# A change to a kernel

A Trainium2 kernel in Tile. Each change is traced through the code before it is run; then its result is given, and at the end why.

## The inputs

From the reference program:

~~~python
D_MODEL = 1024
BATCH = 1
SEQ = 1024
DEPTH = 2
DEC_BATCH = 8
DEC_SEQ = 8
PAST_LEN = 1024
PAGE_SIZE = 128
N_META = 16
N_EVEN = (DEPTH + 1) // 2
N_ODD = DEPTH // 2
D_SSM = D_MODEL // 2
SSM_GROUP = 16
N_SSM_GROUPS = D_SSM // SSM_GROUP
SSM_STATE = 64
HEAD_DIM = 64
N_Q_HEADS = (D_MODEL // 2) // HEAD_DIM
N_KV_HEADS = 2
GQ = N_Q_HEADS // N_KV_HEADS
D_Q = N_Q_HEADS * HEAD_DIM
D_KV = N_KV_HEADS * HEAD_DIM
D_IN_MIX = D_SSM + D_Q + 2 * D_KV
D_OUT_MIX = D_SSM + D_Q
WINDOW = 128
BLOCK = 128
N_BUCKETS = 32
MAX_DISTANCE = 128
CONV_DIM = D_MODEL
CONV_WIDTH = 31
D_FF = 2816
FFN_CONV_WIDTH = 3
EPS = 1e-6
NEG_INF = -1e30
kernel_name = 'hybrid_s5_swa_conformer_decode_step'
_first_inputs = setup_inputs
_narrow_inputs = setup_inputs
~~~

The reference program's inputs, by name, type and shape:

~~~text
x_prompt: float32 [1, 1024, 1024]
x_sample: float32 [8, 8, 1024]
state_ssm_re: float32 [1, 8, 32, 64]
state_ssm_im: float32 [1, 8, 32, 64]
cache_swa_k: float32 [1, 8, 128, 2, 64]
cache_swa_v: float32 [1, 8, 128, 2, 64]
state_conv: float32 [1, 8, 30, 1024]
state_ffn: float32 [2, 8, 2, 2816]
meta_tokens: float32 [16, 1024]
g_mix: float32 [2, 1024]
g_ffn: float32 [2, 1024]
g_final: float32 [1024]
w_in_mix: float32 [1, 1024, 1280]
ssm_lambda_re: float32 [1, 32, 64]
ssm_lambda_im: float32 [1, 32, 64]
ssm_log_step: float32 [1, 32]
ssm_b_re: float32 [1, 32, 64, 16]
ssm_b_im: float32 [1, 32, 64, 16]
ssm_c_re: float32 [1, 32, 16, 64]
ssm_c_im: float32 [1, 32, 16, 64]
ssm_d: float32 [1, 512]
ssm_w_glu: float32 [1, 512, 512]
ssm_b_glu: float32 [1, 512]
rel_bias: float32 [32, 8]
attn_sinks: float32 [1, 8]
w_out_mix: float32 [1, 1024, 1024]
conv_w_pw1: float32 [1, 1024, 2048]
conv_w_dw: float32 [1, 31, 1024]
conv_b_dw: float32 [1, 1024]
conv_ln_g: float32 [1, 1024]
conv_ln_b: float32 [1, 1024]
conv_w_pw2: float32 [1, 1024, 1024]
ffn_w_up: float32 [2, 1024, 5632]
ffn_w_conv: float32 [2, 3, 2816]
ffn_b_conv: float32 [2, 2816]
ffn_w_down: float32 [2, 2816, 1024]
~~~

## The kernel

This version passes the check below. Parts that the changes do not touch are left out, as marked.

~~~python
import math
from contextlib import ExitStack
import numpy as np
import concourse.bass as bass
import concourse.tile as tile
from concourse import mybir
from concourse._compat import with_exitstack
from concourse.masks import make_identity
F32 = mybir.dt.float32
F32R = mybir.dt.float32r
AF = mybir.ActivationFunctionType
OP = mybir.AluOpType
AX = mybir.AxisListType
PSUM = bass.MemoryType.PSUM
DRAM = bass.MemoryType.DRAM
P = 128
# ... lines 17 to 19 left out
NF = DFF // P
# ... lines 21 to 24 left out
HD = 64
# ... lines 26 to 28 left out
NEG = -1e30
INMIX = 1280
NK = 138
NKP = 130
# ... lines 33 to 38 stand in the diff
    def __init__(self, name, n, np_, col0):
# ... lines 40 to 43 left out
        self.col0 = col0
# ... lines 45 to 47 left out
        self.nk = nk
# ... lines 49 to 58 left out
class Pair:
    def __init__(self, a, b):
        self.units = [a, b]
# ... lines 62 to 67 left out
def dap(t, off, dims):
    return bass.AP(tensor=t.tensor, offset=t.offset + off, ap=dims)
class Trunk:
    def __init__(self, ctx, tc, a, o, stop=None, dbg=None):
        self.ctx, self.tc, self.nc = ctx, tc, tc.nc
        self.a, self.o = a, o
        self.A = Stream("A", 528, 528, 0)
# ... lines 75 to 81 stand in the diff
        mk = lambda name, bufs=1, **k: ctx.enter_context(
            tc.tile_pool(name=name, bufs=bufs, reuse_waits="tile", **k))
        self.dram = ctx.enter_context(tc.tile_pool(name="dram", bufs=1, space=DRAM))
        self.psu = ctx.enter_context(tc.tile_pool(name="psu", bufs=3, space=PSUM))
        self.psb = ctx.enter_context(tc.tile_pool(name="psb", bufs=2, space=PSUM))
        self.const = mk("const")
        self.xa = mk("xa")
        self.xb = mk("xb")
# ... lines 90 to 97 stand in the diff
        self.xfD = f("xfD", [P, 2 * 16 * P])
        self.eD = f("eD", [P, 2 * 16 * P])
        self.tD = f("tD", [P, 2 * 16 * 132])
        self.yD = f("yD", [512, 8 * NK])
        self.qD = f("qD", [4, P, 1104])
        self.xbD = f("xbD", [P, KT * 576])
        self.xaD = f("xaD", [P, KT * 528])
        self.bD = f("bD", [8, P, 384])
# ... lines 106 to 111 stand in the diff
    def bank(self, name="bk"):
        return self.psb.tile([P, 512], F32, tag="b", name=name)
    def xtile(self, s, k):
        return (self.xA if s is self.A else self.xB)[:, k, :]
    def actpair(self, kind, k, n, rows=P):
        hi = self.act.tile([P, 576], F32R, tag=f"{kind}{k}h", name=f"{kind}{k}h")
        lo = self.act.tile([P, 576], F32R, tag=f"{kind}{k}l", name=f"{kind}{k}l")
        return hi[:, :n], lo[:, :n]
# ... lines 120 to 130 stand in the diff
    def split(self, src, hi, lo, scale=None, first=None, then=None):
# ... lines 132 to 204 left out
    def mm(self, units):
# ... lines 206 to 214 left out
        nk = units[0].w.nk
        for k in range(nk):
            for u, act, ps in zip(units, acts, out):
# ... lines 218 to 222 left out
                for pi, (wt, xt) in enumerate(((whi, hi), (whi, lo), (wlo, hi))):
                    for ch in range(2):
                        nc.tensor.matmul(ps[:, ch, :c], wt, xt[:, ch * c:(ch + 1) * c],
                                         start=(k == 0 and pi == 0), stop=(k == nk - 1 and pi == 2))
            for u in units if len(units) == 1 else ():
# ... lines 228 to 234 stand in the diff
        for ent in list(self.bg):
            ent[2] += 0.5 * ent[1]
            while ent[2] >= 1:
                ent[2] -= 1
                try:
                    next(ent[0])
                except StopIteration:
                    self.bg.remove(ent)
                    break
    def add_bg(self, gen, rate=1.0):
        self.bg.append([gen, rate, 0.0])
# ... lines 246 to 248 left out
    def rstd(self, ssq, out):
        nc = self.nc
        n = ssq.shape[-1]
        v, y, w, t = (self.small([P, n], nm) for nm in ("v", "y", "w", "t"))
        V = nc.vector
        V.tensor_scalar(v, ssq, 1.0 / D, EPS, op0=OP.mult, op1=OP.add)
        i32 = mybir.dt.int32
        V.tensor_scalar(y.bitcast(i32), v.bitcast(i32), -0.5, 1597463007.0, op0=OP.mult, op1=OP.add)
        for c in (1.0, 0.25, 0.0625):
            V.tensor_tensor(w, y, v, op=OP.mult)
            V.scalar_tensor_tensor(t, y, c, w, op0=OP.mult, op1=OP.mult)
            V.scalar_tensor_tensor(y, t, -3.0, y, op0=OP.add, op1=OP.mult)
        V.tensor_scalar(out, y, -0.125, None, op0=OP.mult)
    def tok_sums(self, s, acc):
        nc = self.nc
        ps = self.psu.tile([P, 2, 512], F32, tag="u", name="psum_s")
# ... lines 265 to 271 left out
        ps = self.psu.tile([P, 2, 512], F32, tag="u", name="psum_r")
# ... lines 273 to 284 left out
        hf = self.t_tile(s.n, "hf")
# ... lines 286 to 299 left out
    def norm(self, s, gcol, kind, st, wait=4):
        for _ in range(wait):
# ... lines 302 to 304 left out
        for _ in range(5):
# ... lines 306 to 314 left out
    def epi_res(self, s, m, st=None):
# ... lines 316 to 325 left out
        self.ident = c.tile([P, P], F32, name="ident", tag="ident")
        self.ones = c.tile([P, P], F32, name="ones", tag="ones")
        self.onesm = c.tile([P, P], F32, name="onesm", tag="onesm")
        self.pt = c.tile([P, 512], F32, name="pt", tag="pt")
        self.hbglu = c.tile([P, 4], F32, name="hbglu", tag="hbglu")
        self.hlng = c.tile([P, 8], F32, name="hlng", tag="hlng")
        self.hlnb = c.tile([P, 8], F32, name="hlnb", tag="hlnb")
# ... lines 333 to 337 left out
    def load_x(self, s):
        nc, a = self.nc, self.a
        xp, xs, meta = a["x_prompt"][0], a["x_sample"].rearrange("b t d -> (b t) d"), a["meta_tokens"]
        kind = "a" if s is self.A else "y"
        self.xrow = []
        for t in range(5):
            for hf in range(2):
                i = 2 * t + hf
                v = self.act.tile([P, 576], F32, tag=f"{kind}{i // 2}{'hl'[i % 2]}", name="xrow")[:, :512]
                cs = slice(512 * hf, 512 * hf + 512)
                if s is self.A and t == 0:
                    nc.sync.dma_start(v[0:NMETA], meta[:, cs])
                    nc.sync.dma_start(v[NMETA:P], xp[0:P - NMETA, cs])
                elif s is self.B and t == 4:
                    nc.sync.dma_start(v[0:64], xp[960:1024, cs])
                    nc.sync.dma_start(v[64:128], xs[:, cs])
                else:
# ... lines 355 to 361 stand in the diff
            self.xA = x
        else:
            self.xB = x
        rows = self.xrow
        ssq = self.const.tile([P, 2, 5], F32, name="ssq" + s.name, tag="ssq" + s.name)
        for t, off in enumerate(s.toks):
            lo = 512 if t == 4 else off
            hi = min(off + P, s.n)
            for hf in range(2):
# ... lines 371 to 388 stand in the diff
        out = self.h0A if s is self.A else self.h0B
        for k in range(KT):
            self.make_h(s, R, self.pc["g_mix"], "a" if s is self.A else "y", k, out)
            yield
    def load_params(self):
        nc, a = self.nc, self.a
        rows = [("g_mix", 16), ("g_ffn", 16), ("g_final", 8), ("ssm_b_glu", 4), ("ssm_d", 4),
# ... lines 396 to 423 stand in the diff
        return self.xb.tile([P, KT, 576], F32, name="xB", tag="xB")
    def spill(self, s):
        t, d = (self.xA, self.xaD) if s is self.A else (self.xB, self.xbD)
# ... lines 427 to 436 left out
    def cmul(self, eng, outr, outi, ar, ai, br, bi, t, u, neg_i=False):
        eng.tensor_tensor(t, ar, br, op=OP.mult)
        eng.tensor_tensor(u, ai, bi, op=OP.mult)
        eng.tensor_tensor(outr, t, u, op=OP.subtract)
        eng.tensor_tensor(t, ar, bi, op=OP.mult)
        eng.tensor_tensor(u, ai, br, op=OP.mult)
        if neg_i:
            self.nc.vector.scalar_tensor_tensor(outi, t, -1.0, u, op0=OP.mult, op1=OP.subtract)
        else:
            eng.tensor_tensor(outi, t, u, op=OP.add)
    def exp_acc(self, out, x, n, r, q):
        V = self.nc.vector
        magic = 12582912.0
        V.tensor_scalar(n, x, 1.0 / math.log(2.0), magic, op0=OP.mult, op1=OP.add)
        V.tensor_scalar(n, n, magic, None, op0=OP.subtract)
        l1 = math.floor(math.log(2.0) * 2 ** 15) / 2 ** 15
# ... lines 453 to 469 stand in the diff
        self.mask16 = pp.tile([P, 16], F32, name="mask16", tag="mask16")
    def prep_loads2(self):
        nc, a, pp = self.nc, self.a, self.prep
        for ri, bn in enumerate(("ssm_b_re", "ssm_b_im")):
            nc.sync.dma_start(self.bt[:, ri], dap(a[bn], 0, [[16, P], [2048, 16], [1, 16]]))
        nc.sync.dma_start(self.mask16, a["c_mask16"])
        self.cns = self.prep.tile([P, 2, 4, P], F32, name="cn", tag="cn")
        for ri, cnm in enumerate(("ssm_c_re", "ssm_c_im")):
# ... lines 478 to 480 left out
        self.h0n = self.prep.tile([P, 2, P], F32, name="h0n", tag="h0n")
        nc.sync.dma_start(self.h0n[:, 0], dap(a["state_ssm_re"], 0, [[P, P], [1, P]]))
        nc.sync.dma_start(self.h0n[:, 1], dap(a["state_ssm_im"], 0, [[P, P], [1, P]]))
    def s5_prep1(self):
        nc = self.nc
# ... lines 486 to 493 stand in the diff
        pl = pp.tile([P, 20, 16], F32, name="pl", tag="pl")
# ... lines 495 to 506 stand in the diff
        for cc in (c1, c2, c3):
            V.scalar_tensor_tensor(th, nn, -cc, th, op0=OP.mult, op1=OP.add)
        lim = 3.1415925
        V.tensor_scalar(th, th, lim, -lim, op0=OP.min, op1=OP.max)
        V.scalar_tensor_tensor(t1, th, -1.0, th, op0=OP.mult, op1=OP.max)
# ... lines 512 to 584 stand in the diff
        def renorm(r, i):
            G.tensor_tensor(q1, r, r, op=OP.mult)
# ... lines 587 to 602 left out
        for _ in range(3):
# ... lines 604 to 606 left out
        w1 = tz[:, 0:256].rearrange("p (a b) -> p a b", a=16)
        w2 = tz[:, 256:512].rearrange("p (a b) -> p a b", a=16)
        ta = pp.tile([P, 2, 16, 16], F32, name="ta", tag="ta")
        tb = pp.tile([P, 2, 16, 9], F32, name="tb", tag="tb")
        for tt, base in ((ta, 0), (tb, 4)):
# ... lines 612 to 615 left out
            while n < tt.shape[3]:
                m = min(n, tt.shape[3] - n)
                bc = lambda ri: e[:, base + lvl, ri, :].unsqueeze(2).to_broadcast([P, 16, m])
                self.cmul(G, tt[:, 0, :, n:n + m], tt[:, 1, :, n:n + m], tt[:, 0, :, 0:m], tt[:, 1, :, 0:m],
# ... lines 620 to 627 stand in the diff
            x1 = self.t_tile(576, "x1").rearrange("p (g m c) -> p g m c", g=4, m=9)
# ... lines 629 to 636 left out
            V.scalar_tensor_tensor(ee[:, 1].rearrange("p g m c -> p (g m c)"),
# ... lines 638 to 644 stand in the diff
                for ri in range(2):
                    nc.tensor.matmul(ps[gi * 32:(gi + 1) * 32, 0:P], bd[:, ri, 4 * j + gi, :],
# ... lines 647 to 653 left out
            for s in range(8):
# ... lines 655 to 672 stand in the diff
                    nc.tensor.transpose(ps[:, gi * P:(gi + 1) * P],
# ... lines 674 to 690 stand in the diff
        sp = self.s5p
        SA = self.area(self.A)
# ... lines 693 to 699 stand in the diff
        m_ = lambda i: SA[:, 1 + i % 2, :512].rearrange("p (g q) -> p g q", g=4)
        x_ = lambda i: SA[:, 3 + i % 2, :4 * NKP].rearrange("p (r g k) -> p r g k", r=2, g=2)
        h_ = lambda i: SA[:, 5 + i % 2, :4 * NK].rearrange("p (r g k) -> p r g k", r=2, g=2)
# ... lines 703 to 709 stand in the diff
            nc.sync.dma_start(SA[:, 1 + i % 2, :512], dap(self.mD, 4 * i * P, [[4096, P], [1, 512]]))
            nc.sync.dma_start(flat3(e_(i)), half(self.eD, i, P))
        def stage1(i):
            u, xf, T, X = u_(i), xf_(i), t_(i), x_(i)
            pr, pi = self.bank("xr"), self.bank("xi")
            for ri, ps in ((0, pr), (1, pi)):
                for gl in range(2):
                    for g2 in range(2):
                        nc.tensor.matmul(ps[g2 * 64:(g2 + 1) * 64, gl * NK:(gl + 1) * NK],
                                         xf[:, ri, gl, g2 * 64:(g2 + 1) * 64], u[:, 2 * gl + g2, :],
                                         start=True, stop=True)
            vr = pr[:, :2 * NK].rearrange("p (g k) -> p g k", g=2)
            vi = pi[:, :2 * NK].rearrange("p (g k) -> p g k", g=2)
            co, si = T[:, 0, :, 1:NKP + 1], T[:, 1, :, 1:NKP + 1]
            t1 = self.t_tile(2 * NKP, "t1").rearrange("p (g k) -> p g k", g=2)
            t2 = self.t_tile(2 * NKP, "t2").rearrange("p (g k) -> p g k", g=2)
            V.tensor_tensor(X[:, 0], vr[:, :, :NKP], co, op=OP.mult)
            V.tensor_tensor(t2, vr[:, :, :NKP], si, op=OP.mult)
            V.tensor_tensor(X[:, 1], vi[:, :, :NKP], co, op=OP.mult)
            V.tensor_tensor(t1, vi[:, :, :NKP], si, op=OP.mult)
            nc.scalar.copy(self.xs[:, 0, 2 * i:2 * i + 2, :], vr[:, :, NKP:NK])
            nc.scalar.copy(self.xs[:, 1, 2 * i:2 * i + 2, :], vi[:, :, NKP:NK])
            V.tensor_tensor(X[:, 1], X[:, 1], t2, op=OP.subtract)
            V.tensor_tensor(X[:, 0], X[:, 0], t1, op=OP.add)
        def stage2(i):
            T, X, H = t_(i), x_(i), h_(i)
# ... lines 736 to 740 left out
            t1 = self.t_tile(2 * NKP, "d1").rearrange("p (g k) -> p g k", g=2)
# ... lines 742 to 748 stand in the diff
            V.tensor_tensor(t1, si, X[:, 1], op=OP.mult)
            V.tensor_tensor(hi, hi, t2, op=OP.add)
# ... lines 751 to 754 left out
        def stage3(i, g2, ys):
            u, m1, E, H = u_(i), m_(i), e_(i), h_(i)
            ps = self.bank("yps")
            hs = slice(64 * g2, 64 * g2 + 64)
            for gl in range(2):
                out = ps[:, gl * NK:(gl + 1) * NK]
                nc.tensor.matmul(out, m1[:, 2 * gl + g2, :], u[:, 2 * gl + g2, :], start=True, stop=False)
                nc.tensor.matmul(out, E[hs, 0, gl, :], H[hs, 0, gl, :], start=False, stop=False)
                nc.tensor.matmul(out, E[hs, 1, gl, :], H[hs, 1, gl, :], start=False, stop=True)
            nc.scalar.copy(ys.rearrange("p (l h) k -> p l h k", h=2)[:, :, g2, :],
# ... lines 765 to 790 stand in the diff
                yield
        hs = self.t_tile(256, "hs").rearrange("p (r b g) -> p r b g", r=2, b=8)
        w = self.t_tile(256, "hw").rearrange("p (r b g) -> p r b g", r=2, b=8)
        ab = lambda ri: self.a8[:, ri, :].unsqueeze(1).to_broadcast([P, 8, 16])
        xv = lambda ri: self.xs[:, ri].rearrange("p g b -> p b g")
        h0 = self.h0
        self.cmul(V, hs[:, 0], hs[:, 1], h0[:, 0], h0[:, 1], ab(0), ab(1), w[:, 0], w[:, 1])
        for ri in range(2):
# ... lines 799 to 802 left out
        ps = self.bank("sps")
        for ri in range(2):
# ... lines 805 to 809 left out
        for ri, (ps_, pp_) in enumerate((("ssm_re_s", "ssm_re_p"), ("ssm_im_s", "ssm_im_p"))):
# ... lines 811 to 822 left out
    def attn_setup(self):
# ... lines 824 to 828 left out
        self.nsink = ap.tile([P, 8], F32, name="nsink", tag="nsink")
# ... lines 830 to 836 stand in the diff
        for b in range(4):
            for kv in range(2):
# ... lines 839 to 853 left out
        for b in range(4):
            for kv in range(2):
                nc.sync.dma_start(self.bias_s[32 * b:32 * b + 32, kv, :],
                                  dap(self.bD, 4 * kv * P * 384 + 127, [[P * 384, 4], [383, 8], [1, 136]]))
    def epi_q(self, s, j):
# ... lines 859 to 865 stand in the diff
            self.nc.scalar.copy(self.kT[:, s.col0:s.col0 + s.n].rearrange("p (a b) -> p a b", a=2), ps[:, :, :s.c])
# ... lines 867 to 877 left out
        ps = self.bank("vps")
# ... lines 879 to 895 left out
        V = nc.vector
        mx = self.small([P, 4], "mx")[:nq, :nh]
        V.tensor_reduce(mx, pt, axis=AX.X, op=OP.max)
# ... lines 899 to 902 left out
        sm = self.small([P, 4], "smx")[:nq, :nh]
# ... lines 904 to 907 left out
    def softmax_fin(self, pt, nh, sm, es):
        V = self.nc.vector
        V.tensor_tensor(sm, sm, es, op=OP.add)
        V.reciprocal(sm, sm)
        for h in range(nh):
            V.tensor_scalar(pt[:, h, :], pt[:, h, :], sm[:, h:h + 1], None, op0=OP.mult)
    def attn_blocks(self, tasks, at):
        nc = self.nc
        ap = self.attn2
        V = nc.vector
        todo = [(t, kv) for t in tasks for kv in range(2)]
        qs, live = {}, {}
# ... lines 920 to 926 left out
# ... lines 927 to 944 stand in the diff
                for k, (vt, ko, m) in enumerate(vsegs):
                    ps = self.bank("tps")
                    v = ps.rearrange("p (h k) -> p h k", h=4)[:m, :, :nq]
                    for h in range(4):
                        nc.tensor.transpose(v[:, h, :], d["P"][:, h, ko:ko + m], self.ident[:nq, :nq])
                    t = ap.tile([P, 4, P], F32, name="PT", tag="PT", bufs=2)[:m, :, :nq]
# ... lines 951 to 956 stand in the diff
                q = qs[i // 2]
                pt = ap.tile([P, 4, 256], F32, name="P", tag="P", bufs=2)[:nq, :, :nk]
# ... lines 959 to 970 left out
                sm, es = self.softmax_rows(pt, nq, 4, nk, self.sink[:, sl], self.nsink[:, sl])
                live[i] = {"P": pt, "s": (sm, es)}
# ... lines 973 to 981 stand in the diff
        st["at"] = at
# ... lines 983 to 998 left out
        SB = self.area(self.B)
        at = self.attn2.tile([P, 4, 576], F32, name="at", tag="at")
        st["at"] = at
        vA, vB, vt = self.vA, self.vB, self.vsT
# ... lines 1003 to 1009 left out
        ps = self.bank("kps")
# ... lines 1011 to 1017 left out
        for nm, cch, c0 in (("swa_k_s", "cache_swa_k", P), ("swa_v_s", "cache_swa_v", 2 * P)):
# ... lines 1019 to 1059 left out
            pt = ap.tile([P, 4, 256], F32, name="P", tag="P", bufs=2).rearrange("p a b -> p (a b)")[:, :272]
# ... lines 1061 to 1082 left out
            t = ap.tile([P, 4, P], F32, name="PT", tag="PT", bufs=2)
# ... lines 1084 to 1099 left out
    def epi_u(self, s, j):
        def epi(ps):
            nc = self.nc
            kk = s.n // 8
            us = self.t_tile(s.n, "us").rearrange("p (s k) -> p s k", s=8)
            dst = us.rearrange("p s (a k) -> p a k s", a=2)
            src = ps[:, :, :s.c].rearrange("p a (k s) -> p a k s", s=8)
# ... lines 1107 to 1113 stand in the diff
        def epi(ps):
# ... lines 1115 to 1129 left out
        ys = {}
# ... lines 1131 to 1149 left out
            G = self.t_tile(600, "G")
# ... lines 1151 to 1196 left out
        st = self.fst
# ... lines 1198 to 1201 left out
        for _ in range(8):
            yield
        ps = self.bank("fps")
# ... lines 1205 to 1211 left out
        for _ in range(3):
            yield
        ps = self.bank("fps")
        fs = self.fst
        segs = ((0, 44), (44, 128), (172, 128), (300, 96))
        for i, (c0, n) in enumerate(segs):
            nc.tensor.transpose(ps[:n, i * P:(i + 1) * P], fs[:, c0:c0 + n], self.ident)
        so = self.t_tile(512, "fso")
        for i, (c0, n) in enumerate(segs):
# ... lines 1221 to 1226 left out
        items = []
# ... lines 1228 to 1271 left out
        for _ in range(8):
# ... lines 1273 to 1285 left out
        cs = self.cst
        for _ in range(8):
            yield
        for c0, n, dst in ((0, 120, 0), (120, 120, 120)):
# ... lines 1290 to 1304 left out
    def conv_bg(self, s, st, per=1):
        nc = self.nc
        V = nc.vector
# ... lines 1308 to 1330 left out
        V.tensor_tensor(acc, cv[0], cv[1], op=OP.add)
# ... lines 1332 to 1334 left out
        for _ in range(3):
# ... lines 1336 to 1353 left out
        for _ in range(4):
# ... lines 1355 to 1357 left out
        for _ in range(5):
# ... lines 1359 to 1385 left out
    def final_out(self, s, st, fast=False):
# ... lines 1387 to 1415 left out
    def build(self):
        nc, a, tc = self.nc, self.a, self.tc
        A, B = self.A, self.B
        self.pools()
        self.ctx.enter_context(tc.manual_schedule())
        items = []
        add = items.append
        bg = lambda g, r: (lambda: self.add_bg(g(), r))
        self.h0A, self.h0B = [], []
        win = a["w_in_mix"][0]
        w2 = a["conv_w_pw2"][0]
# ... lines 1427 to 1429 left out
        def start():
            self.s5p = self.right("s5p")
            self.prep = self.right("prep")
# ... lines 1433 to 1452 stand in the diff
            ks = [Unit(self.wblock(win, 0, KT, 1024), h, s, self.epi_k(s)),
                  Unit(self.wblock(win, 0, KT, 1152), h, s, self.epi_v(s))]
# ... lines 1455 to 1461 stand in the diff
            self.attn2 = tc.alloc_tile_pool(name="attn2", bufs=1, reuse_waits="tile")
# ... lines 1463 to 1473 stand in the diff
                yield
        add(bg(gelu_b, 1))
        nstA, nstB = {}, {}
# ... lines 1477 to 1556 left out
        for _ in self.final_out(B, zB, fast=True):
# ... lines 1558 to 1580 left out
    mask16 = (np.arange(P)[:, None] % 16 == np.arange(16)[None, :]).astype(np.float32)
# ... lines 1582 to 1598 left out
~~~

## The check

Each version is built for the chip and then run in the instruction-level simulator with its race detector on. The run must end, and the outputs must be finite and agree with the reference within bounds. A version can fail by a data race, a semaphore race, a deadlock, NaN or inf, wrong values, a read of memory that it has not written, or a refusal by the build. The simulator fills memory that was never written with NaN and refuses most reads of bytes that still belong to an earlier tile. Tile gives a tile its slot at its first write; tiles of one tag take their slots in the order in which the code first writes them, while other ready work may be reordered; a deadlock over slots is found when the kernel is built. The race detector takes semaphore waits and drains, with what follows from them, as order. Queue order serves between TensorE's matmuls and transposes, except in the row-tile case below; on another engine it does not order a compute instruction's write after an earlier compute instruction's read, whatever the distance. It also counts as data races, when nothing orders them, two engines on one PSUM bank and 32-partition quadrant, reads included; two matmuls from different row tiles of one tiling mode into one bank and quadrant; and two Pool instructions in which different Q7 cores both read or both write the same 16 partitions, the cores being counted from each operand's start partition. A wait on an engine's compute instruction covers its earlier compute instructions. Most reads of SBUF or PSUM bytes last written under another tensor's name are refused, padding included.

## Change 1, to the kernel above

~~~diff
--- before.py
+++ after.py
@@ -33,6 +33,7 @@
 GROUPS = (6, 6, 5, 5)
 NRAW = 4
 NSPL = 5
+NT = 5
 RA = 1.0
 RB = 1.0
 class Stream:
@@ -75,7 +76,7 @@
         self.B = Stream("B", 576, 512, 528)
         self.bg = []
         self.later = []
-        self.now = 0
+        self.now = self.nt = 0
         self.dbg = dbg or {}
     def pools(self):
         tc, ctx = self.tc, self.ctx
@@ -90,8 +91,8 @@
         self.act = mk("act")
         self.wraw = mk("wraw", NRAW)
         self.wsp = mk("wsp", NSPL)
-        self.tr = mk("tr", 5)
-        self.tiny = mk("tiny", 6)
+        self.tr = mk("tr", NT)
+        self.tiny = mk("tiny", 16)
         f = lambda name, shape: self.dram.tile(shape, F32, name=name, tag=name)
         self.uD = f("uD", [P, 32 * NK])
         self.mD = f("mD", [P, 32 * P])
@@ -106,6 +107,9 @@
     def right(self, name, bufs=1):
         return self.tc.alloc_tile_pool(name=name, bufs=bufs, side="right", reuse_waits="tile")
     def t_tile(self, cols=600, name="tt"):
+        while self.later and self.nt - self.later[0][1] > NT - 3:
+            self.tick()
+        self.nt += 1
         return self.tr.tile([P, 600], F32, tag="t", name=name)[:, :cols]
     def small(self, shape, name="sm"):
         return self.tiny.tile(shape, F32, tag="s", name=name, padded_shape=[P, 16])
@@ -120,11 +124,11 @@
     def chain(self, *stages):
         stages[0]()
         if len(stages) > 1:
-            self.later.append((self.now + 1, lambda: self.chain(*stages[1:])))
+            self.later.append((self.now + 1, self.nt, lambda: self.chain(*stages[1:])))
     def tick(self):
         self.now += 1
         while self.later and self.later[0][0] <= self.now:
-            self.later.pop(0)[1]()
+            self.later.pop(0)[2]()
     def flush(self):
         while self.later:
             self.tick()
@@ -228,7 +232,8 @@
                 for i, (k0, n) in enumerate(u.w.cuts):
                     if k == k0 + n - 1:
                         self.split_to(u.w.p0 + i + 1 + NSPL)
-            self.pump()
+            for _ in units:
+                self.pump()
         return out
     def pump(self):
         self.tick()
@@ -355,7 +360,7 @@
                     r0 = s.col0 + s.toks[t] - NMETA
                     nc.sync.dma_start(v, xp[r0:r0 + P, cs])
                 self.xrow.append(v)
-    def take_x(self, s):
+    def take_x(self, s, wait):
         nc = self.nc
         x = self.area(s)[:, :, :s.n]
         if s is self.A:
@@ -371,18 +376,18 @@
                 v = rows[2 * t + hf]
                 junk = self.t_tile(512, "junk")
                 nc.scalar.activation(junk, v, AF.Square, accum_out=ssq[:, hf, t:t + 1])
-                ps = self.bank("xps")
+                ps = self.bank("xps") if s is self.B else self.psu.tile([P, 2, 512], F32, tag="u", name="xps")[:, hf]
                 f = ps.rearrange("p (k m) -> p k m", m=P)
                 for k in range(4):
                     nc.tensor.transpose(f[:, k, :], v[:, k * P:(k + 1) * P], self.ident)
                 (nc.vector.tensor_copy if hf else nc.scalar.copy)(
                     x[:, 4 * hf:4 * hf + 4, lo:hi], f[:, :, lo - off:hi - off])
                 yield
-        sm = self.small([P, 5], "ssum")
-        nc.vector.tensor_tensor(sm, ssq[:, 0], ssq[:, 1], op=OP.add)
-        r = self.small([P, 5], "r0")
-        self.rstd(sm, r)
-        yield
+        r = self.const.tile([P, 5], F32, name="r" + s.name, tag="r" + s.name)
+        nc.vector.tensor_tensor(r, ssq[:, 0], ssq[:, 1], op=OP.add)
+        self.rstd(r, r)
+        for _ in range(wait):
+            yield
         R = self.bcast(s, r, True)
         self.spill(s)
         yield
@@ -396,28 +401,31 @@
                 ("ffn_b_conv", 44), ("conv_b_dw", 8), ("conv_ln_g", 8), ("conv_ln_b", 8),
                 ("ffn_w_conv", 132), ("conv_w_dw", 248)]
         self.pc = {}
-        st = self.t_tile(512, "pst").rearrange("p (t f) -> p t f", t=4)
+        self.tz = self.prep.tile([P, 1152], F32, name="tz", tag="tz")
+        self.pst = self.tz[:, :512].rearrange("p (t f) -> p t f", t=4)
         r = 0
-        for i, (name, n) in enumerate(rows):
+        for name, n in rows:
             self.pc[name] = r
             done = 0
             while done < n:
                 take = min(n - done, P - r % P)
-                nc.gpsimd.dma_start(st[r % P:r % P + take, r // P, :],
+                nc.gpsimd.dma_start(self.pst[r % P:r % P + take, r // P, :],
                                     dap(a[name], done * P, [[P, take], [1, P]]))
                 done += take
                 r += take
-        self.pst, self.npar = st, r
-    def take_params(self):
+        self.npar = r
+    def take_params(self, t0, t1):
         nc = self.nc
         r, pc = self.npar, self.pc
         ps = self.bank("pps")
-        for t in range(4):
+        for t in range(t0, t1):
             n = min(P, r - t * P)
             nc.tensor.transpose(ps[:, t * P:t * P + n], self.pst[:n, t, :], self.ident[:n, :n])
-        nc.vector.tensor_copy(self.pt[:, :r], ps[:, :r])
-        for t, n, w in ((self.hbglu, "ssm_b_glu", 4), (self.hlng, "conv_ln_g", 8), (self.hlnb, "conv_ln_b", 8)):
-            nc.gpsimd.tensor_scalar(t, self.pt[:, pc[n]:pc[n] + w], 0.5, None, op0=OP.mult)
+        r = min(r, t1 * P)
+        nc.vector.tensor_copy(self.pt[:, t0 * P:r], ps[:, t0 * P:r])
+        if t0 == 0:
+            for t, n, w in ((self.hbglu, "ssm_b_glu", 4), (self.hlng, "conv_ln_g", 8), (self.hlnb, "conv_ln_b", 8)):
+                nc.vector.tensor_scalar(t, self.pt[:, pc[n]:pc[n] + w], 0.5, None, op0=OP.mult)
     def area(self, s):
         if s is self.A:
             return self.xa.tile([P, KT, 552], F32, name="xA", tag="xA")
@@ -453,17 +461,19 @@
         V.scalar_tensor_tensor(r, n, -l1, x, op0=OP.mult, op1=OP.add)
         V.scalar_tensor_tensor(r, n, l1 - math.log(2.0), r, op0=OP.mult, op1=OP.add)
         V.tensor_scalar(n, n, 127.0, -126.0, op0=OP.min, op1=OP.max)
+        yield
         V.tensor_scalar(q, r, 1.0 / 5040, None, op0=OP.mult)
         for c in (1 / 720, 1 / 120, 1 / 24, 1 / 6, 0.5, 1.0):
             V.scalar_tensor_tensor(q, q, c, r, op0=OP.add, op1=OP.mult)
+        yield
         bits = n.bitcast(mybir.dt.int32)
         V.tensor_scalar(bits, n, 127.0, 8388608.0, op0=OP.add, op1=OP.mult)
         V.scalar_tensor_tensor(out, q, 1.0, n, op0=OP.add, op1=OP.mult)
     def prep_loads(self):
         nc, a, pp = self.nc, self.a, self.prep
         self.bt = pp.tile([P, 2, 16, 16], F32, name="bt", tag="bt")
-        self.prow = self.t_tile(3 * P + 2, "rows")[:16]
-        rows = self.prow
+        self.prow = pp.tile([P, 2, 4, 9, 16], F32, name="rows", tag="ee").rearrange("p a b c d -> p (a b c d)")[:16]
+        rows = self.prow[:, :3 * P + 2]
         nc.sync.dma_start(rows[:, 3 * P:], dap(a["ssm_log_step"], 0, [[2, 16], [1, 2]]))
         nc.sync.dma_start(rows[:, 0:P], dap(a["ssm_lambda_re"], 0, [[P, 16], [1, P]]))
         nc.sync.dma_start(rows[:, P:2 * P], dap(a["ssm_lambda_im"], 0, [[P, 16], [1, P]]))
@@ -486,8 +496,8 @@
         V, G = nc.vector, nc.gpsimd
         pp = self.prep
         rows = self.prow
-        G.tensor_copy(rows[:, 2 * P:3 * P].rearrange("p (g q) -> p g q", g=2),
-                      rows[:, 3 * P:].unsqueeze(2).to_broadcast([16, 2, 64]))
+        V.tensor_copy(rows[:, 2 * P:3 * P].rearrange("p (g q) -> p g q", g=2),
+                      rows[:, 3 * P:3 * P + 2].unsqueeze(2).to_broadcast([16, 2, 64]))
         ps = self.bank("psp")
         for i in range(3):
             nc.tensor.transpose(ps[:, i * 16:(i + 1) * 16], rows[:, i * P:(i + 1) * P], self.ident[:16, :16])
@@ -495,12 +505,14 @@
         self.pl = pl
         nc.scalar.copy(pl[:, 0:3].rearrange("p a b -> p (a b)"), ps[:, :48])
         lr, li, ls, dt, th, t1, t2, nn, dec, cs, sn, cre, cim, ar, ai, den = (pl[:, i, :] for i in range(16))
-        self.exp_acc(dt, ls, nn, t1, t2)
+        yield
+        yield from self.exp_acc(dt, ls, nn, t1, t2)
         V.tensor_tensor(th, li, dt, op=OP.mult)
         V.tensor_tensor(den, lr, dt, op=OP.mult)
         magic = 12582912.0
         V.tensor_scalar(nn, th, 1.0 / (2 * math.pi), magic, op0=OP.mult, op1=OP.add)
         V.tensor_scalar(nn, nn, magic, None, op0=OP.subtract)
+        yield
         c1 = 6.28125
         c2 = math.floor((2 * math.pi - c1) * 2 ** 21) / 2 ** 21
         c3 = 2 * math.pi - c1 - c2
@@ -512,73 +524,33 @@
         V.tensor_scalar(t1, t1, -1.0, math.pi / 2, op0=OP.mult, op1=OP.add)
         nc.scalar.activation(sn, th, AF.Sin)
         nc.scalar.activation(cs, t1, AF.Sin)
-        self.exp_acc(dec, den, nn, t1, t2)
+        yield
+        yield from self.exp_acc(dec, den, nn, t1, t2)
+        yield
         V.tensor_tensor(den, lr, lr, op=OP.mult)
         V.tensor_tensor(t2, li, li, op=OP.mult)
         V.tensor_tensor(den, den, t2, op=OP.add)
         V.reciprocal(den, den)
         V.tensor_tensor(ar, dec, cs, op=OP.mult)
         V.tensor_tensor(ai, dec, sn, op=OP.mult)
+        yield
         V.tensor_scalar(ar, ar, 1.0, None, op0=OP.subtract)
         V.tensor_tensor(t1, ar, lr, op=OP.mult)
         V.tensor_tensor(t2, ai, li, op=OP.mult)
         V.tensor_tensor(t1, t1, t2, op=OP.add)
         V.tensor_tensor(cre, t1, den, op=OP.mult)
+        yield
         V.tensor_tensor(t1, ai, lr, op=OP.mult)
         V.tensor_tensor(t2, ar, li, op=OP.mult)
         V.tensor_tensor(t1, t1, t2, op=OP.subtract)
         V.tensor_tensor(cim, t1, den, op=OP.mult)
-    def s5_prep(self):
-        nc = self.nc
-        V, G = nc.vector, nc.gpsimd
-        pp, sp = self.prep, self.s5p
-        dec, cs, sn, cre, cim = (self.pl[:, i, :] for i in range(8, 13))
-        bt, cns, h0n, mask16 = self.bt, self.cns, self.h0n, self.mask16
-        tz = pp.tile([P, 1152], F32, name="tz", tag="tz")
-        ap_ = pp.tile([P, 2, 9, 16], F32, name="apw", tag="apw")
-        V.memset(ap_[:, 0, 0, :], 1.0)
-        V.memset(ap_[:, 1, 0, :], 0.0)
-        V.tensor_tensor(ap_[:, 0, 1, :], dec, cs, op=OP.mult)
-        V.tensor_tensor(ap_[:, 1, 1, :], dec, sn, op=OP.mult)
-        tw = pp.tile([P, 4, 16], F32, name="tw", tag="tw")
-        tv = pp.tile([P, 4, 16], F32, name="tv", tag="tv")
-        for m, n in ((1, 1), (2, 2), (4, 4)):
-            bc = lambda ri: ap_[:, ri, m:m + 1, :].to_broadcast([P, n, 16])
-            self.cmul(V, ap_[:, 0, m + 1:m + 1 + n, :], ap_[:, 1, m + 1:m + 1 + n, :],
-                      ap_[:, 0, 1:1 + n, :], ap_[:, 1, 1:1 + n, :], bc(0), bc(1), tw[:, :n], tv[:, :n])
-        apr = pp.tile([P, 2, 8, 16], F32, name="apr", tag="apr")
-        for s in range(8):
-            nc.scalar.copy(apr[:, :, s, :], ap_[:, :, 7 - s, :])
-        self.a8 = sp.tile([P, 2, 16], F32, name="a8", tag="a8")
-        V.tensor_copy(self.a8, ap_[:, :, 8, :])
-        self.r8 = sp.tile([P, 16], F32, name="r8", tag="r8")
-        V.tensor_tensor(self.r8, dec, dec, op=OP.mult)
-        V.tensor_tensor(self.r8, self.r8, self.r8, op=OP.mult)
-        V.tensor_tensor(self.r8, self.r8, self.r8, op=OP.mult)
-        yield
-        bb = pp.tile([P, 2, 16, 16], F32, name="bb", tag="bb")
-        w1 = self.t_tile(256, "w1").rearrange("p (a b) -> p a b", a=16)
-        w2 = self.t_tile(256, "w2").rearrange("p (a b) -> p a b", a=16)
-        cb = lambda c: c.unsqueeze(2).to_broadcast([P, 16, 16])
-        self.cmul(V, bb[:, 0], bb[:, 1], bt[:, 0], bt[:, 1], cb(cre), cb(cim), w1, w2)
-        bd = pp.tile([P, 2, 16, 32], F32, name="bd", tag="bd")
-        G.memset(bd, 0.0)
-        for h in range(2):
-            G.tensor_copy(bd[h * 64:(h + 1) * 64, :, :, h * 16:(h + 1) * 16], bb[h * 64:(h + 1) * 64])
-        ct = pp.tile([P, 2, 16, 16], F32, name="ct", tag="ct")
-        for ri in range(2):
-            ps = self.bank("psc")
-            for t in range(4):
-                nc.tensor.transpose(ps[:, t * P:(t + 1) * P], cns[:, ri, t, :], self.ident)
-            v = ps.rearrange("p (g h c) -> p g h c", g=16, h=2)
-            for h in range(2):
-                nc.scalar.copy(ct[h * 64:(h + 1) * 64, ri], v[h * 64:(h + 1) * 64, :, h, :])
-        ps = self.bank("psh")
-        self.h0 = sp.tile([P, 2, 8, 16], F32, name="h0", tag="h0")
-        for ri in range(2):
-            nc.tensor.transpose(ps[:, ri * P:(ri + 1) * P], h0n[:, ri], self.ident)
-        nc.scalar.copy(self.h0.rearrange("p a b c -> p (a b c)"), ps[:, :256])
-        yield
+        yield
+    def s5_rot(self):
+        nc = self.nc
+        G = nc.gpsimd
+        pp = self.prep
+        cs, sn = self.pl[:, 9, :], self.pl[:, 10, :]
+        tz = self.tz
         e = pp.tile([P, 9, 2, 16], F32, name="e", tag="e")
         q1 = pp.tile([P, 16], F32, name="q1", tag="q1")
         q2 = pp.tile([P, 16], F32, name="q2", tag="q2")
@@ -620,8 +592,72 @@
                           bc(0), bc(1), w1[:, :, :m], w2[:, :, :m])
                 n += m
                 lvl += 1
-        yield
-        dq = lambda t, ri, j, n: dap(t, ri * 16 * n + 4 * j * n, [[32 * n, P], [n, 4], [1, n]])
+        for j in range(4):
+            g4 = slice(4 * j, 4 * j + 4)
+            tt = pp.tile([P, 2, 4, 9, 16], F32, name="tj", tag="tj")
+            t1 = tz[:, 0:576].rearrange("p (g q b) -> p g q b", g=4, q=9)
+            t2 = tz[:, 576:1152].rearrange("p (g q b) -> p g q b", g=4, q=9)
+            f1 = lambda ri: ta[:, ri, g4, :].unsqueeze(2).to_broadcast([P, 4, 9, 16])
+            f2 = lambda ri: tb[:, ri, g4, :].unsqueeze(3).to_broadcast([P, 4, 9, 16])
+            self.cmul(G, tt[:, 0], tt[:, 1], f1(0), f1(1), f2(0), f2(1), t1, t2)
+            for ri in range(2):
+                nc.gpsimd.dma_start(self.dq(self.tD, ri, j, 132),
+                                    tt[:, ri].rearrange("p g q b -> p g (q b)")[:, :, 0:132])
+    def dq(self, t, ri, j, n):
+        return dap(t, ri * 16 * n + 4 * j * n, [[32 * n, P], [n, 4], [1, n]])
+    def s5_prep(self):
+        nc = self.nc
+        V = nc.vector
+        pp, sp = self.prep, self.s5p
+        dec, cs, sn, cre, cim = (self.pl[:, i, :] for i in range(8, 13))
+        bt, cns, h0n, mask16 = self.bt, self.cns, self.h0n, self.mask16
+        ct = pp.tile([P, 2, 16, 16], F32, name="ct", tag="ct")
+        for ri in range(2):
+            ps = self.bank("psc")
+            for t in range(4):
+                nc.tensor.transpose(ps[:, t * P:(t + 1) * P], cns[:, ri, t, :], self.ident)
+            v = ps.rearrange("p (g h c) -> p g h c", g=16, h=2)
+            for h in range(2):
+                nc.scalar.copy(ct[h * 64:(h + 1) * 64, ri], v[h * 64:(h + 1) * 64, :, h, :])
+            yield
+        ap_ = pp.tile([P, 2, 9, 16], F32, name="apw", tag="apw")
+        V.memset(ap_[:, 0, 0, :], 1.0)
+        V.memset(ap_[:, 1, 0, :], 0.0)
+        V.tensor_tensor(ap_[:, 0, 1, :], dec, cs, op=OP.mult)
+        V.tensor_tensor(ap_[:, 1, 1, :], dec, sn, op=OP.mult)
+        tw = pp.tile([P, 4, 16], F32, name="tw", tag="tw")
+        tv = pp.tile([P, 4, 16], F32, name="tv", tag="tv")
+        for m, n in ((1, 1), (2, 2), (4, 4)):
+            bc = lambda ri: ap_[:, ri, m:m + 1, :].to_broadcast([P, n, 16])
+            self.cmul(V, ap_[:, 0, m + 1:m + 1 + n, :], ap_[:, 1, m + 1:m + 1 + n, :],
+                      ap_[:, 0, 1:1 + n, :], ap_[:, 1, 1:1 + n, :], bc(0), bc(1), tw[:, :n], tv[:, :n])
+            yield
+        apr = pp.tile([P, 2, 8, 16], F32, name="apr", tag="apr")
+        for s in range(8):
+            nc.scalar.copy(apr[:, :, s, :], ap_[:, :, 7 - s, :])
+        self.a8 = sp.tile([P, 2, 16], F32, name="a8", tag="a8")
+        nc.scalar.copy(self.a8, ap_[:, :, 8, :])
+        self.r8 = sp.tile([P, 16], F32, name="r8", tag="r8")
+        V.tensor_tensor(self.r8, dec, dec, op=OP.mult)
+        V.tensor_tensor(self.r8, self.r8, self.r8, op=OP.mult)
+        V.tensor_tensor(self.r8, self.r8, self.r8, op=OP.mult)
+        yield
+        bb = pp.tile([P, 2, 16, 16], F32, name="bb", tag="bb")
+        w1 = self.t_tile(256, "w1").rearrange("p (a b) -> p a b", a=16)
+        w2 = self.t_tile(256, "w2").rearrange("p (a b) -> p a b", a=16)
+        cb = lambda c: c.unsqueeze(2).to_broadcast([P, 16, 16])
+        self.cmul(V, bb[:, 0], bb[:, 1], bt[:, 0], bt[:, 1], cb(cre), cb(cim), w1, w2)
+        bd = pp.tile([P, 2, 16, 32], F32, name="bd", tag="bd")
+        V.memset(bd, 0.0)
+        for h in range(2):
+            nc.scalar.copy(bd[h * 64:(h + 1) * 64, :, :, h * 16:(h + 1) * 16], bb[h * 64:(h + 1) * 64])
+        yield
+        ps = self.bank("psh")
+        self.h0 = sp.tile([P, 2, 8, 16], F32, name="h0", tag="h0")
+        for ri in range(2):
+            nc.tensor.transpose(ps[:, ri * P:(ri + 1) * P], h0n[:, ri], self.ident)
+        nc.scalar.copy(self.h0.rearrange("p a b c -> p (a b c)"), ps[:, :256])
+        yield
         for j in range(4):
             g4 = slice(4 * j, 4 * j + 4)
             ee = pp.tile([P, 2, 4, 9, 16], F32, name="ee", tag="ee")
@@ -638,7 +674,19 @@
                                    x1.rearrange("p g m c -> p (g m c)"), -1.0, x2.rearrange("p g m c -> p (g m c)"),
                                    op0=OP.mult, op1=OP.subtract)
             for ri in range(2):
-                nc.sync.dma_start(dq(self.eD, ri, j, P), ee[:, ri, :, 1:9, :].rearrange("p g m c -> p g (m c)"))
+                nc.sync.dma_start(self.dq(self.eD, ri, j, P), ee[:, ri, :, 1:9, :].rearrange("p g m c -> p g (m c)"))
+            yield
+            ff = pp.tile([P, 2, 4, 8, 16], F32, name="ff", tag="cn")
+            y1 = self.t_tile(512, "y1").rearrange("p (g s c) -> p g s c", g=4, s=8)
+            y2 = self.t_tile(512, "y2").rearrange("p (g s c) -> p g s c", g=4, s=8)
+            bc = lambda ri: bb[:, ri, g4, :].unsqueeze(2).to_broadcast([P, 4, 8, 16])
+            ab = lambda ri: apr[:, ri, :, g4].rearrange("p m g -> p g m").unsqueeze(3).to_broadcast([P, 4, 8, 16])
+            V.tensor_tensor(y1, bc(0), ab(0), op=OP.mult)
+            V.tensor_tensor(y2, bc(1), ab(1), op=OP.mult)
+            V.tensor_tensor(ff[:, 0], y1, y2, op=OP.subtract)
+            V.tensor_tensor(y1, bc(0), ab(1), op=OP.mult)
+            V.tensor_tensor(y2, bc(1), ab(0), op=OP.mult)
+            V.tensor_tensor(ff[:, 1], y1, y2, op=OP.add)
             yield
             ps = self.bank("psk")
             for gi in range(4):
@@ -655,18 +703,6 @@
                 nc.sync.dma_start(dap(self.mD, s * 16 * 4096 + 8 * j * P, [[P, 8], [4096, 16], [1, P]]),
                                   z[:, 112 - 16 * s:240 - 16 * s])
             yield
-            ff = pp.tile([P, 2, 4, 8, 16], F32, name="ff", tag="cn")
-            y1 = self.t_tile(512, "y1").rearrange("p (g s c) -> p g s c", g=4, s=8)
-            y2 = self.t_tile(512, "y2").rearrange("p (g s c) -> p g s c", g=4, s=8)
-            bc = lambda ri: bb[:, ri, g4, :].unsqueeze(2).to_broadcast([P, 4, 8, 16])
-            ab = lambda ri: apr[:, ri, :, g4].rearrange("p m g -> p g m").unsqueeze(3).to_broadcast([P, 4, 8, 16])
-            V.tensor_tensor(y1, bc(0), ab(0), op=OP.mult)
-            V.tensor_tensor(y2, bc(1), ab(1), op=OP.mult)
-            V.tensor_tensor(ff[:, 0], y1, y2, op=OP.subtract)
-            V.tensor_tensor(y1, bc(0), ab(1), op=OP.mult)
-            V.tensor_tensor(y2, bc(1), ab(0), op=OP.mult)
-            V.tensor_tensor(ff[:, 1], y1, y2, op=OP.add)
-            yield
             for ri in range(2):
                 ps = self.bank("psf")
                 for gi in range(4):
@@ -674,17 +710,8 @@
                                         ff[:, ri, gi].rearrange("p s c -> p (s c)"), self.ident)
                 xf = self.t_tile(512, "xf")
                 nc.scalar.copy(xf, ps)
-                nc.sync.dma_start(dap(self.xfD, ri * 16 * P + 4 * j * P, [[32 * P, P], [1, 512]]), xf)
-            yield
-            tt = pp.tile([P, 2, 4, 9, 16], F32, name="tj", tag="tj")
-            t1_ = tz[:, 0:576].rearrange("p (g q b) -> p g q b", g=4, q=9)
-            t2_ = tz[:, 576:1152].rearrange("p (g q b) -> p g q b", g=4, q=9)
-            f1 = lambda ri: ta[:, ri, g4, :].unsqueeze(2).to_broadcast([P, 4, 9, 16])
-            f2 = lambda ri: tb[:, ri, g4, :].unsqueeze(3).to_broadcast([P, 4, 9, 16])
-            self.cmul(G, tt[:, 0], tt[:, 1], f1(0), f1(1), f2(0), f2(1), t1_, t2_)
-            for ri in range(2):
-                nc.sync.dma_start(dq(self.tD, ri, j, 132), tt[:, ri].rearrange("p g q b -> p g (q b)")[:, :, 0:132])
-            yield
+                nc.scalar.dma_start(dap(self.xfD, ri * 16 * P + 4 * j * P, [[32 * P, P], [1, 512]]), xf)
+                yield
     def s5_main(self, gA):
         nc = self.nc
         V = nc.vector
@@ -693,7 +720,8 @@
         SB = self.area(self.B)
         self.xs = sp.tile([P, 2, 16, 8], F32, name="xs", tag="xs")
         self.hf = sp.tile([P, 2, 16], F32, name="hf", tag="hfin")
-        u_ = lambda i: SB[:, i % 3, :4 * NK].rearrange("p (g k) -> p g k", g=4)
+        us = lambda i: SA[:, 7, :4 * NK] if i % 4 == 3 else SB[:, i % 4, :4 * NK]
+        u_ = lambda i: us(i).rearrange("p (g k) -> p g k", g=4)
         xf_ = lambda i: SB[:, 3 + i % 2, :512].rearrange("p (r g q) -> p r g q", r=2, g=2)
         t_ = lambda i: SB[:, 5 + i % 2, :528].rearrange("p (r g n) -> p r g n", r=2, g=2)
         e_ = lambda i: (SB[:, 7] if i % 2 else SA[:, 0])[:, :512].rearrange("p (r g q) -> p r g q", r=2, g=2)
@@ -703,7 +731,7 @@
         half = lambda d, i, n: dap(d, 2 * i * n, [[32 * n, P], [16 * n, 2], [1, 2 * n]])
         flat3 = lambda v: v.rearrange("p r g n -> p r (g n)")
         def load1(i):
-            nc.sync.dma_start(SB[:, i % 3, :4 * NK], dap(self.uD, 4 * i * NK, [[32 * NK, P], [1, 4 * NK]]))
+            nc.sync.dma_start(us(i), dap(self.uD, 4 * i * NK, [[32 * NK, P], [1, 4 * NK]]))
             nc.sync.dma_start(flat3(xf_(i)), half(self.xfD, i, P))
             nc.sync.dma_start(flat3(t_(i)), half(self.tD, i, 132))
         def load2(i):
@@ -742,7 +770,7 @@
             t2 = self.t_tile(2 * NKP, "d2").rearrange("p (g k) -> p g k", g=2)
             co, si = T[:, 0, :, 1:NKP + 1], T[:, 1, :, 1:NKP + 1]
             hr, hi = H[:, 0, :, 1:NKP + 1], H[:, 1, :, 1:NKP + 1]
-            nc.gpsimd.memset(H[:, :, :, 0:1], 0.0)
+            V.memset(H[:, :, :, 0:1], 0.0)
             V.tensor_tensor(hr, co, X[:, 0], op=OP.mult)
             V.tensor_tensor(t2, si, X[:, 0], op=OP.mult)
             V.tensor_tensor(hi, co, X[:, 1], op=OP.mult)
@@ -765,26 +793,27 @@
                            ps[:, :2 * NK].rearrange("p (g k) -> p g k", g=2))
             if g2:
                 for t in range(8):
-                    nc.sync.dma_start(dap(self.yD, 4 * i * 16 * 8 * NK + t * NK,
+                    nc.scalar.dma_start(dap(self.yD, 4 * i * 16 * 8 * NK + t * NK,
                                           [[8 * NK, 16], [16 * 8 * NK, 4], [1, NK]]), ys[16 * t:16 * t + 16])
         load1(0)
-        yield
+        load2(0)
+        for _ in range(4):
+            yield
         for i in range(10):
-            if i >= 2:
-                ys = SA[:, 7, :4 * NK].rearrange("p (g k) -> p g k", g=4)
-                stage3(i - 2, 0, ys)
-                yield
-                stage3(i - 2, 1, ys)
-                yield
-            if i < 8:
-                stage1(i)
-                yield
             if 1 <= i < 9:
                 stage2(i - 1)
                 yield
             if i + 1 < 8:
                 load1(i + 1)
             if i < 8:
+                stage1(i)
+                yield
+            if i >= 2:
+                ys = self.t_tile(4 * NK, "ys").rearrange("p (g k) -> p g k", g=4)
+                stage3(i - 2, 0, ys)
+                stage3(i - 2, 1, ys)
+                yield
+            if 1 <= i < 8:
                 load2(i)
             if i in (4, 6, 8):
                 self.s5_gelu(self.A, i // 2 - 2, "a", 0, gA)
@@ -830,7 +859,7 @@
         self.sink_s = ap.tile([P, 2], F32, name="sink_s", tag="sink_s")
         self.nsink_s = ap.tile([P, 2], F32, name="nsink_s", tag="nsink_s")
         rel = self.t_tile(392, "rel")
-        nc.gpsimd.memset(rel[32:33, 0:8], NEG)
+        nc.vector.memset(rel[32:33, 0:8], NEG)
         nc.sync.dma_start(rel[0:32, 0:8], a["rel_bias"])
         nc.sync.dma_start(rel[0:33, 8:392], a["c_onehot"])
         nc.sync.dma_start(self.sink, dap(a["attn_sinks"], 0, [[0, P], [1, 8]]))
@@ -859,7 +888,7 @@
         def epi(ps):
             t = self.t_tile(s.n, "qst")
             self.nc.scalar.copy(t.rearrange("p (a b) -> p a b", a=2), ps[:, :, :s.c])
-            self.nc.sync.dma_start(self.qD[j, :, s.col0:s.col0 + s.n], t)
+            self.nc.scalar.dma_start(self.qD[j, :, s.col0:s.col0 + s.n], t)
         return epi
     def epi_k(self, s):
         def epi(ps):
@@ -927,18 +956,8 @@
         for _ in range(4):
             yield
         n = len(todo)
-        for i in range(n + 3):
-            if 0 <= i - 3:
-                (c0, nq, kc0, nk, bcol, vsegs, oc), kv = todo[i - 3]
-                hs = slice(64 * kv, 64 * kv + 64)
-                d = live.pop(i - 3)
-                ps = self.bank("ops")
-                v = ps.rearrange("p (h k) -> p h k", h=4)[hs, :, :nq]
-                for k, (vt, ko, m) in enumerate(vsegs):
-                    nc.tensor.matmul(v, vt[:m, hs], d["PT"][k], start=(k == 0), stop=(k == len(vsegs) - 1))
-                nc.scalar.copy(at[hs, :, oc:oc + nq], v)
-                yield
-            if 0 <= i - 2 < n:
+        for i in range(n + 2):
+            if i >= 2:
                 (c0, nq, kc0, nk, bcol, vsegs, oc), kv = todo[i - 2]
                 d = live[i - 2]
                 d["PT"] = []
@@ -951,6 +970,10 @@
                     nc.scalar.copy(t, v)
                     d["PT"].append(t)
                     yield
+            if 0 <= i - 1 < n:
+                d = live[i - 1]
+                self.softmax_fin(d["P"], 4, *d["s"])
+                yield
             if i < n:
                 (c0, nq, kc0, nk, bcol, vsegs, oc), kv = todo[i]
                 hs = slice(64 * kv, 64 * kv + 64)
@@ -973,9 +996,15 @@
                 if kv == 0:
                     load_q(i // 2 + 1)
                 yield
-            if 0 <= i - 1 < n:
-                d = live[i - 1]
-                self.softmax_fin(d["P"], 4, *d["s"])
+            if i >= 2:
+                (c0, nq, kc0, nk, bcol, vsegs, oc), kv = todo[i - 2]
+                hs = slice(64 * kv, 64 * kv + 64)
+                d = live.pop(i - 2)
+                ps = self.bank("ops")
+                v = ps.rearrange("p (h k) -> p h k", h=4)[hs, :, :nq]
+                for k, (vt, ko, m) in enumerate(vsegs):
+                    nc.tensor.matmul(v, vt[:m, hs], d["PT"][k], start=(k == 0), stop=(k == len(vsegs) - 1))
+                nc.scalar.copy(at[hs, :, oc:oc + nq], v)
                 yield
     def attn_A(self, st):
         at = self.attn2.tile([P, 4, 576], F32, name="at", tag="at")
@@ -1107,7 +1136,7 @@
             for ch in range(2):
                 nc.scalar.copy(dst[:, ch], src[:, ch])
             for t in range(8):
-                nc.sync.dma_start(dap(self.uD, t * 16 * 32 * NK + 8 * j * NK + s.col0 // 8,
+                nc.scalar.dma_start(dap(self.uD, t * 16 * 32 * NK + 8 * j * NK + s.col0 // 8,
                                       [[NK, 8], [32 * NK, 16], [1, kk]]), us[:, t, :])
         return epi
     def epi_glu(self, s, m, g, kind, k0, out):
@@ -1433,20 +1462,24 @@
             self.attn = tc.alloc_tile_pool(name="attn", bufs=1, reuse_waits="tile")
             self.kT = self.attn.tile([P, 1104], F32, name="kT", tag="kT")
             self.prep_loads()
-            self.load_x(A)
             self.constants()
             self.load_params()
+            self.load_x(A)
             self.load_to(NRAW)
             self.prep_loads2()
-            self.s5_prep1()
-            for _ in self.take_x(A):
-                if len(self.h0A) == 0 and not hasattr(self, "ptdone"):
-                    self.ptdone = True
-                    self.take_params()
+            p1 = self.s5_prep1()
+            for i, _ in enumerate(self.take_x(A, 1)):
+                if i == 4:
+                    self.take_params(0, 1)
+                next(p1, None)
                 self.tick()
+            self.take_params(1, 4)
+            for _ in p1:
+                pass
+            self.s5_rot()
             self.load_x(B)
-            self.add_bg(self.take_x(B), 1)
-            self.add_bg(self.s5_prep(), 1)
+            self.add_bg(self.take_x(B, 4), 2)
+            self.add_bg(self.s5_prep(), 1.5)
         add(start)
         def in_units(s, h):
             us = [Unit(self.wblock(win, 0, KT, j * P), h, s, self.epi_u(s, j)) for j in range(4)]
@@ -1455,7 +1488,7 @@
             return us, ks + [Unit(self.wblock_q(j), h, s, self.epi_q(s, j)) for j in range(4)]
         uA, kA = in_units(A, lambda: self.h0A)
         uB, kB = in_units(B, lambda: self.h0B)
-        items += [Pair(uA[0], uA[1])] + uA[2:] + kA
+        items += [Pair(uA[0], uA[1])] + uA[2:] + kA[:2] + uB + kA[2:]
         def close_prep():
             self.drain_bg()
             self.prep.release()
@@ -1463,11 +1496,11 @@
             self.add_bg(self.attn_setup(), 1)
         add(close_prep)
         gA, gB, yaA, yaB = [], [], [], []
-        items += uB[:1]
+        items += kB[:1]
         add(bg(lambda: self.s5_main(gA), 1))
-        items += uB[1:2]
+        items += kB[1:2]
         add(bg(lambda: self.attn_A(atA), 1))
-        items += uB[2:] + kB
+        items += kB[2:]
         def gelu_b():
             for j in range(4):
                 self.s5_gelu(B, j, "y", 4, gB)
~~~

### Trace

1. Hunks in order.
- `NT = 5`; `self.nt` counts t tiles. `tr` keeps 5 slots, `tiny` goes from 6 to 16.
- `t_tile` ticks while `self.nt - self.later[0][1] > 2`; `later` entries become 3-tuples.
- `mm` pumps once per unit.
- `take_x`: A transposes into `psu` halves, `r` moves to `const`, `wait` yields are added.
- Parameters are staged in `tz` (prep) and taken in two parts.
- `exp_acc` and `s5_prep1` become generators; `prow` goes to tag `ee`.
- `s5_rot` is split out on Pool, with tD written by gpsimd DMAs. `s5_prep` is reordered.
- `s5_main`: four u slots, `ys` in `tr`, new stage order, yD written from the scalar queue.
- `attn_blocks` is reordered; qD, uD and xfD go out from the scalar queue.
- The items are reordered: kA[:2], uB, kA[2:], close_prep, kB.

2. `t_tile` loop: can it spin? `tick` raises `now` by 1 and runs entries whose due value is `now + 1` at append time, so each pass brings the head closer and pops it before calling it. A nested `t_tile` sees a list without that entry. Appends carry growing `now`, so the FIFO stays sorted. The printed producer and consumer agree on `[2]`.

3. Could the nested tick run a stage while `stage1` holds both `psb` banks (`pr`, `pi`)? A chain stage calling `bank()` there would need `pr`'s slot, whose readers are emitted later. The guard fires only after three t tiles since the stamp with no tick. `pump` begins with `self.tick()`, and an entry is due at the next tick. In one pump `s5_main` at rate 1 advances at most one step, with two t tiles in stage1 or stage2 and one in the `ys` step; the printed `attn_blocks` steps take none. Whether any chain stage calls `bank()` stands partly in lines left out, so this is a residual risk without a printed failure.

4. Parameters. Rows: 16+16+8+4+4+44+8+8+8+132+248 = 496. `take_params(0, 1)` fills pt[:, 0:128]; conv_ln_b ends at column 116, so hbglu, hlng and hlnb read written columns. It runs at i=4, while g_mix is first needed after the ten transpose yields. `take_params(1, 4)`: the last n is 496-384=112, and the copy covers 128:496, all written by transposes. `tz` is overwritten by Pool only in `s5_rot`, emitted after both takes; it is the same tile, so Tile adds the WAR wait.

5. `prow` is a 1152-column tile under tag `ee`, cut to 386 columns. Columns 384:386 are DMA-written and 256:384 come from `V.tensor_copy`, before the three transposes. The first real `ee` comes in `s5_prep`, after p1 is exhausted by `for _ in p1: pass`. One slot, clean handover.

6. `take_x(A)`: each step takes a `psu` tile and writes and reads only `[:, hf]`, one bank. 3×2+2 = 8 banks in all. `rstd(r, r)` reads ssq first into `v` and writes `out` last, so aliasing is harmless. `r` in `const` cannot be recycled across the yields.

7. `s5_prep1` yields only between operations on `pl`, a private tile. Indices 9 and 10 are cs and sn, as `s5_rot` takes them; 8 to 12 match in `s5_prep`.

8. `s5_rot`: `tt` (tag `tj`, one slot) is written by Pool, then read by two gpsimd DMAs; j+1 waits on DMAs already issued ahead of it, so no cycle. f1 gives [P,4,1,16] and f2 [P,4,9,1], both broadcast to [P,4,9,16]. `t1`, `t2` use tz 0:576 and 576:1152. All printed operands are SBUF fp32, legal on Pool, starting at partition 0, so each core stays on its own partitions. Transfers are fp32 to fp32. Whether left-out lines name `V` here or `G` in `s5_prep` cannot be told.

9. `s5_prep`: `ct` consumes `cns` before `ff` takes tag `cn` (both 1024 columns). For j, `ff` is written, `psk` runs, then the `psf` transposes read `ff`; `ff` of j+1 comes afterwards. x1/x2, y1/y2 and xf live inside one step. The `bd` memset on Vector and its copies on ScalarE are cross-engine and tracked. `apr` and `bb` are written before use.

10. `s5_main` slots. Regions: SB 0-2 and SA7 for u, SB3-4 xf, SB5-6 t, SB7/SA0 e, SA1-2 m, SA3-4 x, SA5-6 h; SA7 is 552 wide and 4·NK=552.
- i=0: load1(1), stage1(0); load2(0) came earlier.
- i=1: stage2(0) reads t(0), then load1(2) overwrites slot t0; stage1(1); load2(1).
- i=2: stage2(1), load1(3) puts u in SA7, stage1(2), stage3(0) reads u(0), m(0), e(0), h(0); load2(2) then overwrites slot 0.
- i=5: stage2(4) writes h slot 0, last read by stage3(2) at i=4. load1(6) takes u slot 2, last read by u(2)'s stage3 at i=4; u(3) in SA7 is still live and untouched.
- i=9: only stage3(7), with e(7) from i=7.
Everything closes.

11. `ys`: both stage3 calls and the eight DMAs come without a yield, and stage3 calls no `t_tile`, so one `tr` slot suffices. At i=4 gelu j=0 needs groups of i=0 and 1; stage3(2) is already emitted. yD writes from the scalar queue and later reads are on different queues. The Trainium skill says that even DMAs sharing an engine or queue are not ordered and that the completion semaphore is what orders them; yD is a Tile DRAM tile, so those waits come from its tracking.

12. `attn_blocks`: at i, the transposes read P(i-2), fin handles i-1, the scores write P(i) into the slot of i-2, and the matmuls read PT(i-2). P needs two slots; PT is filled and emptied in one iteration. Fin of n-1 is at i=n, its output at i=n+1, and the range is n+2. sm/es live until the next iteration, inside 16 `tiny` slots.

13. Item order. Is h0B full when uB starts? The pair gives 8·2=16 pumps and four single items 32, together 48. `take_x(B, 4)` at rate 2 takes one step per pump: 10+4+1+8 = 23 yields. Closed. Its bcast lands about pump 15 while two `psu` tiles accumulate; it takes the third, with its reader in the same call. The whole of uD is written before `s5_main`, stronger than before. Kind `a` is reused at gelu (i=4), after kA. `p0` and block order are set in lines left out; the printed lines do not show whether they follow the items.

14. Space: ten more small tiles, while staging moves into existing prep tags; the total cannot be formed.

15. Weighing: no printed line gives a certain fault. The riskiest new access is u(i+1) loaded before stage3(i-2); `SA[:, 7, :4 * NK] if i % 4 == 3 else SB[:, i % 4, :4 * NK]` closes it, since indices i-2 to i+1 fall in four different slots. The remaining doubt is a slot deadlock through a nested tick or weight order. The forecast is a pass.

Verdict before the run: it passes the check (chance of passing: 70 in 100).

### Result

The version produced NaN or inf.

~~~text
NonfiniteError: yD_92 has 36864 nan elements, 50%
~~~

## Trying a fix

The message names yD: 36864 NaN elements, 50%, so the access covers 73728 = 128 x 576, one `s5_gelu(B, j, ...)` tile. The rows of one j come from groups i = 2j and 2j+1 of `s5_main`. `pump` adds `0.5 * ent[1]`, so rate 1 gives one step per two pumps. After `s5_main` is added, `kB[1:]` supplies 5 x 8 = 40 pumps, 20 steps; before the change nine units supplied 36. Step 20 ends with `stage3(3)`. If `gelu_b` yields once per j, its j=2 comes at step 23: `stage3(4)` is written, `stage3(5)` comes at step 27, so half the rows were never written. Moving uB ahead of `close_prep` set this off. The repair must finish `s5_main` before `gelu_b` is added; a drain there does not depend on counts and also completes gA for what follows.

~~~diff
--- before.py
+++ after.py
@@ -1506,4 +1506,5 @@
                 self.s5_gelu(B, j, "y", 4, gB)
                 yield
+        add(lambda: self.drain_bg())
         add(bg(gelu_b, 1))
         nstA, nstB = {}, {}
~~~

All eight groups are written into yD before any B read is emitted, so Tile gives each read its wait. h0B was consumed by kB by then, so kind "y" is free. The drain also completes `attn_A` early; its left-out consumers likely come later and only gain from that. `drain_bg` is already called in `close_prep`, so no new mechanism enters, and no space is added. A race or slot deadlock hidden behind the NaN remains the main doubt; a pass is likelier. Chance of passing: 74 in 100.

The patched version passed the check.

The run confirms that finishing the generators first removes the NaN; whether j=2 was the failing read was not shown, and the patched version was not run on a chip. It cures the fault with more order than needed. "The repair must finish `s5_main`" is too strong: j needs only pairs 2j and 2j+1. Given up is the interleaving of the rest of `s5_main` and `attn_A` with `gelu_b` and with the units that follow. The try's word on left-out consumers was a guess. The other hunks were not tested alone.

## Why change 1 failed

The rule that decides the case comes from the code and Tile's tracing: a read of a DRAM tile waits only for writes issued earlier in program order. A read issued before its write has nothing to wait for.

What protected these lines before the change was distance alone, with no line that tied `gelu_b` to `s5_main`. A chip would read whatever DRAM holds and give wrong numbers (not run).

The trace in hindsight. Step 13 fell short: its counts for h0B and its order for uD hold, but it never counted `s5_main` against `add(bg(gelu_b, 1))`. Step 11 checked only an A-side call, then assumed "those waits come from its tracking"; tracking covers only writes already traced.

The printed lines showed it. The old yields of `s5_main` up to its last `stage3` number 1+1+2+24+3+2+3 = 36, exactly the steps that its 72 pumps gave, at eight pumps a unit, so the last `stage3` was issued just before `gelu_b`. The new yields up to the last `stage3` number 31 against 20 steps. Step 15 was therefore false in saying that no printed line gives a certain fault; it ranked slot reuse, a nested tick and weight order as the risks and missed this one. The patched version replaces the count by `self.drain_bg()`.

To carry over. When a change touches the items, yields or rates of background generators that share a buffer, show that each read is issued after all the writes it needs. An explicit finish of the needed writes shows it; where only distance separates the two, recount the steps at the real pump rate.
